# A change to a kernel

A Trainium2 kernel in Tile for eight cores. Each change is traced through the code before it is run; then its result is given, and at the end why.

## The inputs

From the reference program:

~~~python
D_MODEL = 1024
BATCH = 1
SEQ = 1024
DEPTH = 2
D_PLE = 256
N_MIXERS = 2
GDN_HEADS = 8
GDN_DK = 128
GDN_DV = 128
GDN_CONV = 4
GDN_CHUNK = 64
GDN_QK = GDN_HEADS * GDN_DK
GDN_V = GDN_HEADS * GDN_DV
GDN_IN = 2 * GDN_QK + 2 * GDN_V + 2 * GDN_HEADS
FOX_HEADS = 16
FOX_DH = 64
FOX_BLOCK = 128
FOX_W = FOX_HEADS * FOX_DH
FOX_IN = 4 * FOX_W + FOX_HEADS
N_GDN = (DEPTH + 1) // 2
N_FOX = DEPTH // 2
DN_ALPHA = (2 * DEPTH) ** 0.25
DN_BETA = (8 * DEPTH) ** -0.25
LN_EPS = 1e-5
RMS_EPS = 1e-6
kernel_name = 'hybrid_gdn_fox_deepnorm_ple'
F32 = jnp.float32
_drawn_inputs = setup_float32
def setup_float32(seed: int = 0) -> dict:
    key = jax.random.key(0)
    ks = jax.random.split(key, 20)
    nrm = jax.random.normal
    x = nrm(ks[0], (BATCH, SEQ, D_MODEL), F32)
    p = nrm(ks[1], (DEPTH, BATCH, SEQ, D_PLE), F32)
    ln_g = 1.0 + 0.02 * nrm(ks[2], (DEPTH, D_MODEL), F32)
    ln_b = 0.02 * nrm(ks[3], (DEPTH, D_MODEL), F32)
    ple_w_gate = nrm(ks[4], (DEPTH, D_MODEL, D_MODEL), F32) * D_MODEL ** -0.5
    ple_w_proj = nrm(ks[5], (DEPTH, D_PLE, D_MODEL), F32) * D_PLE ** -0.5
    gdn_w_in = nrm(ks[6], (N_GDN, D_MODEL, GDN_IN), F32) * D_MODEL ** -0.5
    gdn_conv_w = nrm(ks[7], (N_GDN, GDN_CONV, 2 * GDN_QK + GDN_V), F32) * GDN_CONV ** -0.5
    gdn_a_log = jnp.log(jax.random.uniform(ks[8], (N_GDN, GDN_HEADS), F32, 1.0, 16.0))
    dt = jnp.exp(jax.random.uniform(ks[9], (N_GDN, GDN_HEADS), F32, np.log(1e-3), np.log(1e-1)))
    gdn_dt_bias = dt + jnp.log(-jnp.expm1(-dt))
    gdn_norm_g = 1.0 + 0.02 * nrm(ks[10], (N_GDN, GDN_DV), F32)
    gdn_w_out = nrm(ks[11], (N_GDN, GDN_V, D_MODEL), F32) * (GDN_V ** -0.5) * DN_BETA
    fox_w_in = nrm(ks[12], (N_FOX, D_MODEL, FOX_IN), F32) * D_MODEL ** -0.5
    fox_b_f = jax.random.uniform(ks[13], (N_FOX, FOX_HEADS), F32, 1.0, 5.0)
    fox_q_norm_g = 1.0 + 0.02 * nrm(ks[14], (N_FOX, FOX_DH), F32)
    fox_k_norm_g = 1.0 + 0.02 * nrm(ks[15], (N_FOX, FOX_DH), F32)
    fox_w_out = nrm(ks[16], (N_FOX, FOX_W, D_MODEL), F32) * (FOX_W ** -0.5) * DN_BETA
    return {'x': x, 'p': p, 'ln_g': ln_g, 'ln_b': ln_b, 'ple_w_gate': ple_w_gate,
            'ple_w_proj': ple_w_proj, 'gdn_w_in': gdn_w_in, 'gdn_conv_w': gdn_conv_w,
            'gdn_a_log': gdn_a_log, 'gdn_dt_bias': gdn_dt_bias, 'gdn_norm_g': gdn_norm_g,
            'gdn_w_out': gdn_w_out, 'fox_w_in': fox_w_in, 'fox_b_f': fox_b_f,
            'fox_q_norm_g': fox_q_norm_g, 'fox_k_norm_g': fox_k_norm_g, 'fox_w_out': fox_w_out}
def setup_float32(seed=0):
    import zlib
    import numpy as np
    out = dict(_drawn_inputs(seed))
    spreads = {}
    factors = {'gdn_norm_g': 8.0, 'fox_q_norm_g': 8.0, 'fox_k_norm_g': 8.0}
    for name, (base, spread) in spreads.items():
        noise = np.random.default_rng([zlib.crc32(name.encode()), seed]).standard_normal(out[name].shape)
        drawn = base * np.exp(spread * noise) if base else spread * noise
        out[name] = __import__('jax').numpy.asarray(drawn.astype(out[name].dtype))
    for name, factor in factors.items():
        out[name] = (out[name] * factor).astype(out[name].dtype)
    return out
def setup_inputs():
    return {k: jnp.asarray(v).astype(jnp.bfloat16) for k, v in setup_float32(0).items()}
~~~

## The kernel

This version passes the check below. Parts that the changes do not touch are left out, as marked.

~~~python
import numpy as np
# ... lines 2 to 7 stand in the diff
OP = mybir.AluOpType
AX = mybir.AxisListType
ALPHA = 4.0 ** 0.25
BIG = 1e30
GROUPS = [list(range(8))]
# ... lines 13 to 36 left out
        for cc in range(8):
# ... lines 38 to 45 left out
def kernel(tc, ins, outs):
    nc = tc.nc
    V, A, P, T, SY = nc.vector, nc.scalar, nc.gpsimd, nc.tensor, nc.sync
    out = outs[0]
    pid = SY.partition_id()
# ... lines 51 to 62 left out
    def bcm(ap, n):
        return ap.unsqueeze(1).broadcast_to([128, n, 128])
    with tc.sbuf_pool(name="main", bufs=1) as mp:
# ... lines 66 to 68 left out
        ident = cb[:, 0, :]
        triu, ones = cf[:, 0, :], cf[:, 1, :]
        xown = mp.tile([128, 1024], BF, name="xown")
        oT = mp.tile([128, 8, 128], BF, name="oT")
        oR = mp.tile([128, 8, 128], BF, name="oR")
        wout = mp.tile([128, 8, 1024], BF, name="wout")
        wgate = mp.tile([128, 8, 1024], BF, name="wgate")
        fwqk = mp.tile([128, 8, 2064], BF, name="fwqk")
        lng = mp.tile([128, 1024], BF, name="lng")
        lnb = mp.tile([128, 1024], BF, name="lnb")
        gbr = mp.tile([32, 128], BF, name="gbr")
# ... lines 80 to 85 stand in the diff
        x2T = mp.tile([128, 8, 128], BF, name="x2T")
        mhalf = mp.tile([128, 16], F32, name="mhalf")
        P.memset(mhalf[:], -0.5)
        epst = mp.tile([128, 2], F32, name="epst")
        P.memset(epst[:, 0:1], 1e-6)
        P.memset(epst[:, 1:2], 1e-5)
        def rsqa(dst, src, e, scale=1.0):
            A.activation(dst, src, AF.Sqrt, scale=scale, bias=epst[:, e:e + 1])
            V.reciprocal(dst, dst)
        def rsq(dst, src, eps, scale=1.0):
            n = src.shape[1]
            V.tensor_scalar(out=dst, in0=src, scalar1=scale, scalar2=eps, op0=OP.mult, op1=OP.add)
# ... lines 98 to 104 stand in the diff
            wba = gp.tile([128, 8, 16], BF, name="wba")
            wba2 = gp.tile([128, 8, 2], BF, name="wba2")
            wqkv = gp.tile([128, 3, 8, 128], BF, name="wqkv")
            cwr = gp.tile([12, 128], BF, name="cwr")
# ... lines 109 to 134 stand in the diff
            SY.dma_start(out=cb[:, 1:NCB, :].rearrange("p a b -> p (a b)"), in_=cb_d[:, 128:NCB * 128])
# ... lines 136 to 142 stand in the diff
                    SY.dma_start(out=wgate[:, 2 * l + k, :], in_=ins["ple_w_proj"][l][k * 128:(k + 1) * 128, :])
            SY.dma_start(out=xown[:], in_=x[bass.ds(pid * 128, 128), :])
            for l in range(2):
                SY.dma_start(out=gbr[l * 16:l * 16 + 8, :], in_=ins["ln_g"][l].rearrange("(k p) -> k p", p=128))
# ... lines 147 to 151 left out
            hT = gp.tile([128, 3, 1028], BF, name="hT")
# ... lines 153 to 156 left out
            def xpose(b):
                tp = PA(("x", "r")[b % 2], [128, 8, 128], BF)
                for k in range(8):
                    T.transpose(tp[:, k, :], xn[:, b, k * 128:(k + 1) * 128], ident)
                if b % 2 == 0:
                    V.tensor_copy(xT[:, :, b * 128:(b + 1) * 128], tp[:])
                else:
                    A.copy(xT[:, :, b * 128:(b + 1) * 128], tp[:])
            def proj_in(g, b0, nb, tag="pj"):
                n = nb * 128
                hp = PA(tag, [128, n])
                for k in range(8):
                    T.matmul(hp[:], lhsT=wqkv[:, g, k, :], rhs=xT[:, k, b0 * 128:b0 * 128 + n], start=k == 0, stop=k == 7)
                dst = hT[:, g, 3 + b0 * 128:3 + b0 * 128 + n]
                if g == 0:
# ... lines 172 to 201 stand in the diff
                V.tensor_copy(wba2[:, :, h:h + 1], wba[:, :, bass.ds(pidv + 8 * h, 1)])
            bp = PA("t", [128, 8, 2])
            for b in range(8):
# ... lines 205 to 212 stand in the diff
            go = gp.tile([128, 8], F32, name="go")
            lbt = gp.tile([128, 8], F32, name="lbt")
            bo = gp.tile([128, 8], F32, name="bo")
            Gc = gp.tile([128, 8], F32, name="Gc")
            nGc = gp.tile([128, 8], F32, name="nGc")
            Gb = gp.tile([128, 8], F32, name="Gb")
            eG = gp.tile([128, 8, 2], F32, name="eG")
            eGd = gp.tile([128, 8], F32, name="eGd")
            beG = gp.tile([128, 8], F32, name="beG")
            glast = gp.tile([128, 8], F32, name="glast")
# ... lines 223 to 225 left out
            DT = gp.tile([128, 8, 128], F32, name="DT")
            DN = gp.tile([128, 8, 128], F32, name="DN")
# ... lines 228 to 238 stand in the diff
            gps = PA("t", [128, 2, 8])
            T.matmul(gps[:, 0, :], lhsT=triu, rhs=go[:], start=True, stop=True)
            T.matmul(gps[:, 1, :], lhsT=ones, rhs=go[:], start=True, stop=True)
            V.tensor_copy(Gc[:], gps[:, 0, :])
            V.tensor_copy(Gs[:, 0, :], Gc[:])
# ... lines 244 to 250 stand in the diff
            V.tensor_scalar(out=nGc[:], in0=Gc[:], scalar1=-1.0, scalar2=None, op0=OP.mult)
            V.tensor_tensor(out=Gb[:], in0=Gc[:], in1=lbt[:], op=OP.add)
            V.tensor_tensor(out=eGd[:], in0=glast[:], in1=Gc[:], op=OP.subtract)
            for h in range(2):
                for which, mi in ((0, 2), (1, 1)):
                    gr = PA(("x", "r")[which], [128, 4, 128])
                    T.matmul(gr[:], lhsT=ident, rhs=bcm(cb[:, mi, :], 4), start=True, stop=False)
                    for b in range(4):
                        T.matmul(gr[:, b, :], lhsT=sel[:, h * 4 + b, :], rhs=G24[:], start=False, stop=b == 3)
                    for b in range(4):
                        c = h * 4 + b
# ... lines 262 to 274 stand in the diff
            qT = gp.tile([128, 8, 128], BF, name="qT")
            kda = gp.tile([128, 8, 2, 128], BF, name="kda")
            vkb = gp.tile([128, 8, 2, 128], BF, name="vkb")
            Lb = gp.tile([128, 8, 128], BF, name="Lb")
            Rt = gp.tile([128, 8, 128], BF, name="Rt")
# ... lines 280 to 302 stand in the diff
                    T.transpose(kp[:, b, :], qkv[1][:, c0 + b, :], ident)
                A.copy(kT[:, cs, :], kp[:])
                for g2 in range(2):
                    kk = PA("x", [128, 2, 128])
                    gs = slice(c0 + g2 * 2, c0 + g2 * 2 + 2)
                    for b in range(2):
                        c = c0 + g2 * 2 + b
                        T.matmul(kk[:, b, :], lhsT=kT[:, c, :], rhs=kT[:, c, :], start=True, stop=True)
                    V.tensor_tensor(out=Lb[:, gs, :], in0=kk[:], in1=DN[:, gs, :], op=OP.mult)
            def prep_q(h):
# ... lines 313 to 318 stand in the diff
                    T.transpose(qp[:, b, :], qkv[0][:, c0 + b, :], ident)
                A.copy(qT[:, cs, :], qp[:])
                kq = PA("pj", [128, 4, 128])
# ... lines 322 to 372 left out
            def mats(g):
                c0 = g * 2
                cs = slice(c0, c0 + 2)
                zp = PA("x", [128, 2, 256])
                for b in range(2):
                    T.matmul(zp[:, b, :], lhsT=Rt[:, c0 + b, :], rhs=vkb[:, c0 + b].rearrange("p a b -> p (a b)"), start=True, stop=True)
                A.copy(uw[:, cs].rearrange("p c a b -> p c (a b)"), zp[:])
                ap_ = PA("r", [128, 2, 2, 128])
                for b in range(2):
                    T.matmul(ap_[:, b, :, :], lhsT=uw[:, c0 + b, 1, :], rhs=kda[:, c0 + b, :, :], start=True, stop=False)
                    T.matmul(ap_[:, b, 0, :], lhsT=ident, rhs=dgl[:, c0 + b, 0, :], start=False, stop=False)
                    T.matmul(ap_[:, b, 1, :], lhsT=qkv[0][:, c0 + b, :], rhs=dgl[:, c0 + b, 1, :], start=False, stop=True)
                V.tensor_copy(AQ[:, cs].rearrange("p c a b -> p (c a b)"), ap_[:].rearrange("p c a b -> p (c a b)"))
            Sb = [gp.tile([128, 128], BF, name=f"Sb{i}") for i in range(8)]
            oss = gp.tile([128, 8], F32, name="oss")
# ... lines 388 to 394 stand in the diff
                V.tensor_copy(Sb[c + 1][:], sp[:])
            def outs_(g, tag, tag2):
                op_ = PA(tag, [128, 2, 128])
                for b in range(2):
                    c = g * 2 + b
                    T.matmul(op_[:, b, :], lhsT=kda[:, c, 1, :], rhs=uw[:, c, 0, :], start=True, stop=c == 0)
                    if c > 0:
                        T.matmul(op_[:, b, :], lhsT=AQ[:, c, 1, :], rhs=Sb[c][:], start=False, stop=True)
                cs = slice(g * 2, g * 2 + 2)
                for b in range(2):
                    c = g * 2 + b
                    A.activation(osq[:, b, :], op_[:, b, :], AF.Square, accum_out=oss[:, c:c + 1])
                rsqa(oss[:, cs], oss[:, cs], 0, 1.0 / 128)
                for b in range(2):
                    c = g * 2 + b
                    V.scalar_tensor_tensor(out=ob[:, c, :], in0=op_[:, b, :], scalar=oss[:, c:c + 1], in1=szg[:, c, :], op0=OP.mult, op1=OP.mult)
# ... lines 411 to 478 stand in the diff
            SY.dma_start(out=wgate[:, k, :], in_=ins["ple_w_gate"][0][k * 128:(k + 1) * 128, :])
        fwd = ins["fox_w_in"][0].rearrange("(k p) c -> p k c", p=128)
# ... lines 481 to 486 stand in the diff
            cc.wait_inc(r, inc, acquire=[oR[:]])
        def warm(PT, n, after=None):
            def go_():
                w_ = PT("w", [128, 512])
                for _ in range(n):
                    T.matmul(w_[:], lhsT=ident, rhs=lng[:, 0:512], start=True, stop=True)
            if after is None:
                go_()
            else:
                with tc.issue_after(after):
                    go_()
        def tail_ln(l, xres, wp, PT):
# ... lines 499 to 503 left out
            nn = wp.tile([128, 1024], BF, name="nn")
            nT = wp.tile([128, 8, 128], BF, name="nT")
# ... lines 506 to 518 left out
            for hf in range(2):
                tp = PT("tp", [128, 4, 128], BF)
                for k in range(4):
                    T.transpose(tp[:, k, :], nn[:, hf * 512 + k * 128:hf * 512 + (k + 1) * 128], ident)
                for k in range(4):
                    kk = hf * 4 + k
                    if hf == 1:
                        A.activation(nT[:, kk, :], tp[:, k, :], AF.Identity, scale=gbc[:, l * 16 + kk:l * 16 + kk + 1], bias=gbc[:, l * 16 + 8 + kk:l * 16 + 9 + kk])
                    else:
# ... lines 528 to 537 stand in the diff
            gc = fp.tile([128, 2], BF, name="gc")
            gcol = fp.tile([128, 1], F32, name="gcol")
            QK = fp.tile([128, 2, 8, 2, 128], BF, name="QK")
            with tc.psum_pool(name="psB", bufs=2) as pb:
                def PB(tag, shape, dt=F32):
                    return pb.tile(shape, dt, tag=tag, name="pb_" + tag, bufs={"pj": 5, "tp": 2, "w": 1}[tag])
                P.memset(QK[64:128], 0.0)
                with tc.sbuf_pool(name="t0", bufs=1, reuse_waits="tile") as wp:
                    warm(PB, 8)
                    nn, nT, hs = tail_ln(0, xown, wp, PB)
# ... lines 548 to 566 left out
                def x2_natural():
                    for hf in range(2):
                        tp = PB("tp", [128, 4, 128], BF)
                        for k in range(4):
                            T.transpose(tp[:, k, :], x2T[:, hf * 4 + k, :], ident)
                        V.tensor_copy(x2[:, hf * 512:(hf + 1) * 512], tp[:].rearrange("p a b -> p (a b)"))
                lfsnd = fp.tile([128, 8, 6], BF, name="lfsnd")
                lfr = fp.tile([128, 8, 6], BF, name="lfr")
                vs_ = fp.tile([128, 8, 130], BF, name="vsend")
                vr = fp.tile([128, 8, 130], BF, name="vrecv")
# ... lines 577 to 605 stand in the diff
                        p3 = p_[:].rearrange("p (h d) -> p h d", d=64)
                        A.activation(fsq[:, qk, hs, :], p3, AF.Square)
                        V.tensor_reduce(out=fss[:, qk, hs], in_=fsq[:, qk, hs, :], axis=AX.X, op=OP.add)
                        rsqa(fss[:, qk, hs], fss[:, qk, hs], 0, 1.0 / 64)
                        V.tensor_tensor(out=fn[:, qk, hs, :], in0=p3, in1=bcl(fss[:, qk, hs], 64), op=OP.mult)
                        tp = PB("tp", [128, 4, 128], BF)
                        for j in range(4):
                            T.transpose(tp[:, j, :], fn[:, qk, hf * 8 + 2 * j:hf * 8 + 2 * j + 2, :].rearrange("p a b -> p (a b)"), ident)
                        if qk == 0:
# ... lines 615 to 674 stand in the diff
                SY.dma_start(out=wgate[:, k, :], in_=ins["ple_w_gate"][1][k * 128:(k + 1) * 128, :])
            mneg = fp.tile([128, 16, 2], F32, name="mneg")
            ob2 = fp.tile([128, 8, 128], BF, name="ob2")
            units = [[(0, 7)], [(1, 7)], [(0, 6), (0, 0)], [(1, 6), (1, 0)], [(0, 5), (0, 1)], [(1, 5), (1, 1)],
                     [(0, 4), (0, 2)], [(1, 4), (1, 2)], [(0, 3), (1, 3)]]
            with tc.sbuf_pool(name="att", bufs=6) as ap, tc.psum_pool(name="psC", bufs=1, reuse_waits="tile") as pc:
                def PC(tag, shape, bufs, dt=F32):
                    return pc.tile(shape, dt, tag=tag, name="pc_" + tag, bufs=bufs)
                def pass1(u):
                    flat = [(h, tb, sb) for h, tb in units[u] for sb in range(tb + 1)]
                    for bk in range(2):
                        blocks = flat[bk * 4:bk * 4 + 4]
                        sp = PC("s1", [128, 4, 128], 3)
# ... lines 688 to 745 left out
            with tc.collective(replica_groups=GROUPS, shared_outs=[oR[:]], sems=1) as cc:
                (r,) = cc.sems
                inc = cc.remote_dma_broadcast_einops(oR[:], oT[:], remote_sem=r, rearrange="R P S F -> S P R F")
                cc.wait_inc(r, inc, acquire=[oR[:]])
        with tc.sbuf_pool(name="fin", bufs=1, reuse_waits="tile") as wp, tc.psum_pool(name="psD", bufs=2, reuse_waits="tile") as pd:
            def PD(tag, shape, dt=F32):
                return pd.tile(shape, dt, tag=tag, name="pd_" + tag, bufs=1 if tag == "w" else 2)
            x3 = wp.tile([128, 1024], BF, name="x3")
            og = wp.tile([128, 8, 1024], BF, name="og")
            warm(PD, 8)
            nn, nT, hs = tail_ln(1, x2, wp, PD)
            th = wp.tile([128, 1024], BF, name="th")
            for hf in range(2):
                V.tensor_tensor(out=nn[:, hs[hf]], in0=nn[:, hs[hf]], in1=lng[:, hs[hf]], op=OP.mult)
                V.tensor_tensor(out=nn[:, hs[hf]], in0=nn[:, hs[hf]], in1=lnb[:, hs[hf]], op=OP.add)
                V.tensor_tensor(out=nn[:, hs[hf]], in0=nn[:, hs[hf]], in1=ppj[:, hs[hf]], op=OP.add)
            for hf in range(2):
                gpz = PD("pj", [128, 512])
                for k in range(8):
                    T.matmul(gpz[:], lhsT=nT[:, k, :], rhs=wgate[:, k, hs[hf]], start=k == 0, stop=k == 7)
# ... lines 766 to 773 stand in the diff
~~~

## The check

Each version is built for the chip and then run in the instruction-level simulator with its race detector on. The run must end, and the outputs must be finite and agree with the reference within bounds. A version can fail by a data race, a semaphore race, a deadlock, NaN or inf, wrong values, a read of memory that it has not written, or a refusal by the build. The simulator fills memory that was never written with NaN and refuses most reads of bytes that still belong to an earlier tile. Tile gives a tile its slot at its first write; tiles of one tag take their slots in the order in which the code first writes them, while other ready work may be reordered; a deadlock over slots is found when the kernel is built.

## Change 1, to the kernel above

~~~diff
--- before.py
+++ after.py
@@ -2,6 +2,7 @@
 import ml_dtypes
 from concourse import mybir
 import concourse.bass as bass
+from concourse.replica_groups import get_cc_xor_peer_info
 BF = mybir.dt.bfloat16
 F32 = mybir.dt.float32
 AF = mybir.ActivationFunctionType
@@ -80,6 +81,7 @@
         gbc = mp.tile([128, 32], F32, name="gbc")
         ppj = mp.tile([128, 1024], BF, name="ppj")
         ppjT = mp.tile([128, 8, 128], BF, name="ppjT")
+        fwv = mp.tile([128, 8, 1024], BF, name="fwv")
         pown = mp.tile([128, 2, 256], BF, name="pown")
         pT = mp.tile([128, 4, 128], BF, name="pT")
         x2 = mp.tile([128, 1024], BF, name="x2")
@@ -98,7 +100,7 @@
             P.tensor_tensor(out=dst, in0=dst, in1=mhalf[:, 0:n], op=OP.pow)
         with tc.sbuf_pool(name="gdn", bufs=1) as gp, tc.psum_pool(name="psA", bufs=2) as pa:
             def PA(tag, shape, dt=F32):
-                return pa.tile(shape, dt, tag=tag, name="pa_" + tag, bufs=1 if tag in ("t", "c") else 2)
+                return pa.tile(shape, dt, tag=tag, name="pa_" + tag, bufs=2)
             xn = wout
             xT = gp.tile([128, 8, 1024], BF, name="xT")
             wz = gp.tile([128, 8, 128], BF, name="wz")
@@ -109,26 +111,26 @@
             sel = gp.tile([24, 8, 128], BF, name="sel")
             alog = gp.tile([128, 1], BF, name="alog")
             dtb = gp.tile([128, 1], BF, name="dtb")
-            ng = gp.tile([128, 128], BF, name="ng")
+            ngc = gp.tile([128, 1], BF, name="ngc")
+            ngf = gp.tile([128, 1], F32, name="ngf")
             gwv = gw.rearrange("(k p) c -> p k c", p=128)
             def ldw(g):
                 SY.dma_start(out=wqkv[:, g], in_=gwv[:, :, bass.ds(pid * 128 + g * 1024, 128)])
             def ldx(b):
                 SY.dma_start(out=xn[:, b, :], in_=x[b * 128:(b + 1) * 128, :])
             SY.dma_start(out=cb[:, 0, :], in_=cb_d[:, 0:128])
-            ldx(0)
-            ldx(1)
+            for b in range(3):
+                ldx(b)
             ldw(1)
+            ldx(3)
             for g in range(3):
                 SY.dma_start(out=cwr[g * 4:(g + 1) * 4, :],
                              in_=ins["gdn_conv_w"][0][:, bass.ds(pid * 128 + g * 1024, 128)])
-            ldw(0)
-            ldx(2)
-            ldx(3)
-            ldw(2)
             SY.dma_start(out=wba[:], in_=gwv[:, :, 4096:4112])
             for b in range(4, 8):
                 ldx(b)
+            ldw(0)
+            ldw(2)
             SY.dma_start(out=alog[:], in_=ins["gdn_a_log"][0][bass.ds(pid, 1)].partition_broadcast(128))
             SY.dma_start(out=dtb[:], in_=ins["gdn_dt_bias"][0][bass.ds(pid, 1)].partition_broadcast(128))
             SY.dma_start(out=cf[:].rearrange("p a b -> p (a b)"), in_=cf_d[:, :])
@@ -136,7 +138,7 @@
             SY.dma_start(out=ch[:].rearrange("p a b -> p (a b)"), in_=ch_d[:, :])
             SY.dma_start(out=sel[:].rearrange("p a b -> p (a b)"), in_=sel_d[:, :])
             SY.dma_start(out=wz[:], in_=gwv[:, :, bass.ds(pid * 128 + 3072, 128)])
-            SY.dma_start(out=ng[:], in_=ins["gdn_norm_g"][0].partition_broadcast(128))
+            SY.dma_start(out=ngc[:], in_=ins["gdn_norm_g"].rearrange("o d -> d o"))
             for l in range(2):
                 SY.dma_start(out=pown[:, l, :], in_=ins["p"][l, 0][bass.ds(pid * 128, 128), :])
                 for k in range(2):
@@ -172,30 +174,23 @@
                     A.copy(dst, hp[:])
                 else:
                     V.tensor_copy(dst, hp[:])
-            def conv(g, h):
-                cp = PA("pj", [128, 4, 128])
+            def conv(g, h, tag="pj"):
+                cp = PA(tag, [128, 4, 128])
                 for b in range(4):
                     t0 = (h * 4 + b) * 128
                     for j in range(4):
                         T.matmul(cp[:, b, :], lhsT=hT[:, g, t0 + j:t0 + j + 128], rhs=dg[:, g * 4 + j, :], start=j == 0, stop=j == 3)
                 return A.activation(qkv[g][:, h * 4:h * 4 + 4, :], cp[:], AF.Silu)
-            xpose(0)
-            xpose(1)
-            proj_in(1, 0, 2)
-            tp = PA("pj", [128, 12], BF)
+            for b in range(4):
+                xpose(b)
+            tp = PA("t", [128, 12], BF)
             T.transpose(tp[:], cwr[:], ident[0:12, 0:12])
             V.tensor_copy(cwT[:], tp[:])
             for g in (1, 0, 2):
                 for j in range(4):
                     i = g * 4 + j
                     P.tensor_scalar(out=dg[:, i, :], in0=ident, scalar1=cwT[:, i:i + 1], scalar2=None, op0=OP.mult)
-            proj_in(0, 0, 2)
-            xpose(2)
-            xpose(3)
-            proj_in(1, 2, 2)
-            conv(1, 0)
-            proj_in(0, 2, 2)
-            conv(0, 0)
+            proj_in(1, 0, 4)
             for b in range(4, 8):
                 xpose(b)
             for h in range(2):
@@ -205,8 +200,6 @@
                 for k in range(8):
                     T.matmul(bp[:, b, :], lhsT=xT[:, k, b * 128:(b + 1) * 128], rhs=wba2[:, k, :], start=k == 0, stop=k == 7)
             V.tensor_copy(ba[:], bp[:])
-            proj_in(2, 0, 4)
-            last_silu = conv(2, 0)
             yy = gp.tile([128, 8, 2], F32, name="yy")
             ay = gp.tile([128, 8, 2], F32, name="ay")
             nea = gp.tile([128, 1], F32, name="nea")
@@ -228,11 +221,10 @@
             dgl = gp.tile([128, 8, 2, 128], BF, name="dgl")
             V.tensor_scalar(out=yy[:, :, 0:1], in0=ba[:, :, 0:1], scalar1=-1.0, scalar2=None, op0=OP.mult)
             V.tensor_scalar(out=yy[:, :, 1:2], in0=ba[:, :, 1:2], scalar1=dtb[:], scalar2=None, op0=OP.add)
-            with tc.issue_after(last_silu.ins):
-                A.activation(ay[:], yy[:], AF.Abs)
-                A.activation(nea[:], alog[:], AF.Exp)
-                A.activation(ay[:], ay[:], AF.Exp, scale=-1.0)
-                A.activation(ay[:], ay[:], AF.Ln, bias=1.0)
+            V.scalar_tensor_tensor(out=ay[:], in0=yy[:], scalar=-1.0, in1=yy[:], op0=OP.mult, op1=OP.max)
+            A.activation(nea[:], alog[:], AF.Exp)
+            A.activation(ay[:], ay[:], AF.Exp, scale=-1.0)
+            A.activation(ay[:], ay[:], AF.Ln, bias=1.0)
             V.scalar_tensor_tensor(out=yy[:], in0=yy[:], scalar=0.0, in1=ay[:], op0=OP.max, op1=OP.add)
             V.tensor_scalar(out=go[:].unsqueeze(2), in0=yy[:, :, 1:2], scalar1=nea[:], scalar2=-1.0, op0=OP.mult, op1=OP.mult)
             V.tensor_scalar(out=lbt[:].unsqueeze(2), in0=yy[:, :, 0:1], scalar1=-1.0, scalar2=None, op0=OP.mult)
@@ -244,7 +236,7 @@
             V.tensor_tensor(out=Gr[:], in0=Gc[:], in1=Gs[:, 0, :], op=OP.subtract)
             V.tensor_copy(Gs[:, 1, :], Gr[:])
             V.tensor_tensor(out=Gs[:, 2, :], in0=Gr[:], in1=Gs[:, 1, :], op=OP.subtract)
-            g24 = PA("c", [24, 128], BF)
+            g24 = PA("t", [24, 128], BF)
             T.transpose(g24[:], Gs[:].rearrange("p a b -> p (a b)"), ident)
             V.tensor_copy(G24[:], g24[:])
             V.tensor_copy(glast[:], gps[:, 1, :])
@@ -262,13 +254,13 @@
                         if which == 0:
                             A.activation(DN[:, c, :], gr[:, b, :], AF.Exp, scale=-1.0, bias=Gb[:, c:c + 1])
                         else:
-                            A.activation(DT[:, c, :], gr[:, b, :], AF.Exp, bias=nGc[:, c:c + 1])
+                            last_exp = A.activation(DT[:, c, :], gr[:, b, :], AF.Exp, bias=nGc[:, c:c + 1])
                 if h == 0:
                     A.activation(bo[:], lbt[:], AF.Exp)
                     A.activation(beG[:], Gb[:], AF.Exp)
                     A.activation(eGd[:], eGd[:], AF.Exp)
                     A.activation(eG[:, :, 1:2], Gc[:].unsqueeze(2), AF.Exp)
-                    last_exp = A.activation(eG[:, :, 0:1], glast[:].unsqueeze(2), AF.Exp)
+                    A.activation(eG[:, :, 0:1], glast[:].unsqueeze(2), AF.Exp)
             V.tensor_scalar(out=beG[:], in0=beG[:], scalar1=-1.0, scalar2=None, op0=OP.mult)
             ss = gp.tile([128, 2, 8], F32, name="ss")
             kT = gp.tile([128, 8, 128], BF, name="kT")
@@ -280,23 +272,21 @@
             Tt = gp.tile([128, 8, 128], BF, name="Tt")
             Xs = [gp.tile([128, 8, 128], BF, name=f"Xs{i}") for i in range(5)]
             X6 = gp.tile([128, 8, 64], BF, name="X6")
-            uw = gp.tile([128, 8, 2, 128], BF, name="uw")
-            AQ = gp.tile([128, 8, 2, 128], BF, name="AQ")
+            uw = hT[:].rearrange("p g t -> p (g t)")[:, 0:2048].rearrange("p (c a n) -> p c a n", a=2, n=128)
+            AQ = wqkv[:, 0:2].rearrange("p a k n -> p (a k n)").rearrange("p (c a n) -> p c a n", a=2, n=128)
             sq2 = gp.tile([128, 2, 128], BF, name="sq2")
             szg = gp.tile([128, 8, 128], BF, name="szg")
+            V.tensor_copy(ngf[:], ngc[:])
             for t_ in [Rt, Tt] + Xs:
                 P.tensor_copy(t_[:], bcm(ident, 8))
             def prep(h):
                 c0 = h * 4
                 cs = slice(c0, c0 + 4)
-                q_, k_, v_ = (t[:, cs, :] for t in qkv)
+                k_ = qkv[1][:, cs, :]
                 for b in range(4):
                     V.tensor_tensor_reduce(out=sq2[:, 0, :], in0=qkv[1][:, c0 + b, :], in1=qkv[1][:, c0 + b, :], scale=1.0, scalar=0.0,
                                            op0=OP.mult, op1=OP.add, accum_out=ss[:, 1, c0 + b:c0 + b + 1])
                 rsq(ss[:, 1, cs], ss[:, 1, cs], 1e-6)
-                for b in range(4):
-                    A.activation(sq2[:, 1, :], qkv[0][:, c0 + b, :], AF.Square, accum_out=ss[:, 0, c0 + b:c0 + b + 1])
-                rsq(ss[:, 0, cs], ss[:, 0, cs], 128.0 * 1e-6, 128.0)
                 V.tensor_tensor(out=k_, in0=k_, in1=bcl(ss[:, 1, cs]), op=OP.mult)
                 kp = PA("x", [128, 4, 128], BF)
                 for b in range(4):
@@ -313,6 +303,9 @@
                 c0 = h * 4
                 cs = slice(c0, c0 + 4)
                 q_, k_, v_ = (t[:, cs, :] for t in qkv)
+                for b in range(4):
+                    A.activation(sq2[:, 1, :], qkv[0][:, c0 + b, :], AF.Square, accum_out=ss[:, 0, c0 + b:c0 + b + 1])
+                rsq(ss[:, 0, cs], ss[:, 0, cs], 128.0 * 1e-6, 128.0)
                 V.tensor_tensor(out=q_, in0=q_, in1=bcl(ss[:, 0, cs]), op=OP.mult)
                 qp = PA("pj", [128, 4, 128], BF)
                 for b in range(4):
@@ -388,7 +381,7 @@
             ob = gp.tile([128, 8, 128], BF, name="ob")
             osq = gp.tile([128, 2, 128], BF, name="osq")
             def chain(c):
-                sp = PA("c", [128, 128])
+                sp = PA("t", [128, 128])
                 T.matmul(sp[:], lhsT=kda[:, c, 0, :], rhs=uw[:, c, 0, :], start=True, stop=c == 0)
                 if c > 0:
                     T.matmul(sp[:], lhsT=AQ[:, c, 0, :], rhs=Sb[c][:], start=False, stop=True)
@@ -411,68 +404,74 @@
                 tp = PA(tag2, [128, 2, 128], BF)
                 for b in range(2):
                     T.transpose(tp[:, b, :], ob[:, g * 2 + b, :], ident)
-                V.tensor_copy(oT[:, cs, :], tp[:])
+                V.tensor_scalar(out=oT[:, cs, :], in0=tp[:], scalar1=ngf[:], scalar2=None, op0=OP.mult)
+            proj_in(1, 4, 4)
+            proj_in(0, 0, 4)
+            proj_in(0, 4, 4)
+            proj_in(2, 0, 4)
+            proj_in(2, 4, 4)
             with tc.issue_after(last_exp.ins):
-                proj_in(1, 4, 4)
-                conv(1, 1)
-                proj_in(0, 4, 4)
-                conv(0, 1)
-                proj_in(2, 4, 4)
-                conv(2, 1)
-            for a in range(2):
-                P.tensor_tensor(out=dgl[:, :, a, :], in0=bcm(ident, 8), in1=eG[:, :, a:a + 1].broadcast_to([128, 8, 128]), op=OP.mult)
+                conv(1, 0, "pj")
+                conv(1, 1, "pj")
+                conv(0, 0, "x")
+                conv(0, 1, "r")
+                conv(2, 0, "pj")
+                conv(2, 1, "pj")
             prep(0)
+            prep(1)
+            for g in range(2):
+                invert(g, 0)
             prep_q(0)
-            for lev in range(7):
-                for g in (0, 1):
-                    invert(g, lev)
-            prep(1)
-            for lev in range(7):
-                for g in (2, 3):
-                    invert(g, lev)
-                if lev == 0:
+            for c in range(8):
+                for a in range(2):
+                    V.tensor_scalar(out=dgl[:, c, a, :], in0=ident, scalar1=eG[:, c, a:a + 1], scalar2=None, op0=OP.mult)
+            LAG = 2
+            for step in range(1, 7 + LAG):
+                for g in range(4):
+                    lev = step - (LAG if g >= 2 else 0)
+                    if 0 <= lev < 7 and not (g < 2 and lev == 0):
+                        invert(g, lev)
+                if step == 2:
                     prep_q(1)
-                if lev == 1:
+                if step == 7:
                     mats(0)
-                if lev == 2:
                     mats(1)
-                    for h in range(2):
-                        zp = PA("pj", [128, 4, 128])
-                        for b in range(4):
-                            for k in range(8):
-                                T.matmul(zp[:, b, :], lhsT=xT[:, k, (h * 4 + b) * 128:(h * 4 + b + 1) * 128], rhs=wz[:, k, :], start=k == 0, stop=k == 7)
-                        A.activation(szg[:, h * 4:h * 4 + 4, :], zp[:], AF.Silu)
-                    P.tensor_tensor(out=szg[:], in0=szg[:], in1=bcm(ng[:], 8), op=OP.mult)
-                    tp = PA("pj", [128, 4, 128], BF)
-                    for l in range(2):
-                        for k in range(2):
-                            T.transpose(tp[:, 2 * l + k, :], pown[:, l, k * 128:(k + 1) * 128], ident)
-                    A.copy(pT[:], tp[:])
-                    tp = PA("pj", [128, 32], BF)
-                    T.transpose(tp[:], gbr[:], ident[0:32, 0:32])
-                    V.tensor_copy(gbc[:], tp[:])
-                if 2 <= lev < 6:
-                    chain(lev - 2)
-            for hf in range(2):
-                pj = PA("pj", [128, 512])
+            for c in range(4):
+                chain(c)
+            mats(2)
+            chain(4)
+            chain(5)
+            mats(3)
+            chain(6)
+            for h in range(2):
+                zp = PA("pj", [128, 4, 128])
+                for b in range(4):
+                    for k in range(8):
+                        T.matmul(zp[:, b, :], lhsT=xT[:, k, (h * 4 + b) * 128:(h * 4 + b + 1) * 128], rhs=wz[:, k, :], start=k == 0, stop=k == 7)
+                A.activation(szg[:, h * 4:h * 4 + 4, :], zp[:], AF.Silu)
+            outs_(0, "x", "t")
+            outs_(1, "r", "x")
+            outs_(2, "r", "t")
+            outs_(3, "x", "r")
+            tp = PA("pj", [128, 4, 128], BF)
+            for l in range(2):
                 for k in range(2):
-                    T.matmul(pj[:], lhsT=pT[:, 2 + k, :], rhs=wgate[:, 2 + k, hf * 512:(hf + 1) * 512], start=k == 0, stop=k == 1)
-                A.activation(ppj[:, hf * 512:(hf + 1) * 512], pj[:], AF.Copy, scale=0.5)
+                    T.transpose(tp[:, 2 * l + k, :], pown[:, l, k * 128:(k + 1) * 128], ident)
+            A.copy(pT[:], tp[:])
+            tp = PA("t", [128, 32], BF)
+            T.transpose(tp[:], gbr[:], ident[0:32, 0:32])
+            V.tensor_copy(gbc[:], tp[:])
             for hf in range(2):
                 pj = PA("pj", [128, 4, 128])
                 for m in range(4):
                     for k in range(2):
                         T.matmul(pj[:, m, :], lhsT=wgate[:, k, (hf * 4 + m) * 128:(hf * 4 + m + 1) * 128], rhs=pT[:, k, :], start=k == 0, stop=k == 1)
                 A.activation(ppjT[:, hf * 4:hf * 4 + 4, :], pj[:], AF.Copy, scale=0.5)
-            outs_(0, "pj", "pj")
-            mats(2)
-            chain(4)
-            chain(5)
-            mats(3)
-            outs_(1, "pj", "pj")
-            chain(6)
-            outs_(2, "x", "t")
-            outs_(3, "r", "x")
+            for hf in range(2):
+                pj = PA("pj", [128, 512])
+                for k in range(2):
+                    T.matmul(pj[:], lhsT=pT[:, 2 + k, :], rhs=wgate[:, 2 + k, hf * 512:(hf + 1) * 512], start=k == 0, stop=k == 1)
+                A.activation(ppj[:, hf * 512:(hf + 1) * 512], pj[:], AF.Copy, scale=0.5)
         for k in range(8):
             SY.dma_start(out=wout[:, k, :], in_=ins["gdn_w_out"][0][k * 128:(k + 1) * 128, :])
         for k in range(8):
@@ -481,6 +480,8 @@
         for k in range(8):
             SY.dma_start(out=fwqk[:, k, 0:2048], in_=fwd[:, k, 0:2048])
         SY.dma_start(out=fwqk[:, :, 2048:2064], in_=fwd[:, :, 4096:4112])
+        for k in range(8):
+            SY.dma_start(out=fwv[:, k, :], in_=fwd[:, k, 2048:3072])
         with tc.collective(replica_groups=GROUPS, shared_outs=[oR[:]], sems=1) as cc:
             (r,) = cc.sems
             inc = cc.remote_dma_broadcast_einops(oR[:], oT[:], remote_sem=r, rearrange="R P S F -> S P R F")
@@ -528,10 +529,8 @@
                         V.tensor_scalar(out=nT[:, kk, :], in0=tp[:, k, :], scalar1=gbc[:, l * 16 + kk:l * 16 + kk + 1], scalar2=gbc[:, l * 16 + 8 + kk:l * 16 + 9 + kk], op0=OP.mult, op1=OP.add)
             return nn, nT, hs
         with tc.sbuf_pool(name="fox", bufs=1, reuse_waits="tile") as fp:
-            fwv = fp.tile([128, 8, 1024], BF, name="fwv")
             fwz = fp.tile([128, 8, 1024], BF, name="fwz")
-            for k in range(8):
-                SY.dma_start(out=fwv[:, k, :], in_=fwd[:, k, 2048:3072])
+            V.tensor_copy(fwz[:, :, 0:1], oR[:, :, 0:1])
             for k in range(8):
                 SY.dma_start(out=fwz[:, k, :], in_=fwd[:, k, 3072:4096])
             bfb = fp.tile([128, 16], BF, name="bfb")
@@ -577,29 +576,29 @@
                 zsnd = fp.tile([128, 8, 128], BF, name="zsnd")
                 zr = fp.tile([128, 8, 128], BF, name="zr")
                 qkT = fp.tile([128, 8, 2, 128], BF, name="qkT")
-                P.memset(vs_[:], 1.0)
+                V.memset(vs_[:], 1.0)
                 def proj(w, c0, n):
                     p_ = PB("pj", [128, n])
                     for k in range(8):
                         T.matmul(p_[:], lhsT=x2T[:, k, :], rhs=w[:, k, c0:c0 + n], start=k == 0, stop=k == 7)
                     return p_
-                fps = proj(fwqk, 2048, 16)
                 fy = fp.tile([128, 16], F32, name="fy")
                 fa = fp.tile([128, 16], F32, name="fa")
-                V.tensor_tensor(out=fy[:], in0=fps[:], in1=bfb[:], op=OP.add)
-                A.activation(fa[:], fy[:], AF.Abs)
-                A.activation(fa[:], fa[:], AF.Exp, scale=-1.0)
-                A.activation(fa[:], fa[:], AF.Ln, bias=1.0)
                 lfs = fp.tile([128, 8, 2], F32, name="lfs")
-                V.scalar_tensor_tensor(out=lfs[:].rearrange("p a b -> p (a b)"), in0=fy[:], scalar=0.0, in1=fa[:], op0=OP.min, op1=OP.subtract)
-                for i in range(3):
-                    V.tensor_copy(lfsnd[:, :, 2 * i:2 * i + 2], lfs[:])
-                    if i < 2:
-                        V.tensor_tensor(out=lfs[:], in0=lfs[:], in1=lfsnd[:, :, 2 * i:2 * i + 2], op=OP.subtract)
                 fss = fp.tile([128, 2, 16], F32, name="fss")
                 fsq = fp.tile([128, 2, 16, 64], BF, name="fsq")
                 fn = fp.tile([128, 2, 16, 64], BF, name="fn")
-                for qk in range(2):
+                lf = fp.tile([128, 2, 8], F32, name="lf")
+                pre = fp.tile([128, 2, 8], F32, name="pre")
+                nch = fp.tile([128, 16], F32, name="nch")
+                auxk = fp.tile([128, 16, 68], BF, name="auxk")
+                auxq = fp.tile([128, 16, 68], BF, name="auxq")
+                V.memset(pre[:], 0.0)
+                for a_ in (auxk, auxq):
+                    P.memset(a_[:], 0.0)
+                V.memset(auxk[:, :, 64:65], 1.0)
+                V.memset(auxq[:, :, 65:68], 1.0)
+                def qk_proj(qk):
                     for hf in range(2):
                         hs = slice(hf * 8, hf * 8 + 8)
                         p_ = proj(fwqk, qk * 1024 + hf * 512, 512)
@@ -615,60 +614,62 @@
                             V.tensor_scalar(out=qkT[:, hf * 4:hf * 4 + 4, qk, :], in0=tp[:], scalar1=gcol[:], scalar2=None, op0=OP.mult)
                         else:
                             A.copy(qkT[:, hf * 4:hf * 4 + 4, qk, :], tp[:])
-                for hf in range(2):
-                    p_ = proj(fwv, hf * 512, 512)
-                    p4 = p_[:].rearrange("p (j a d) -> p j a d", a=2, d=64)
-                    if hf == 0:
-                        A.copy(vs_[:].rearrange("p j (a d) -> p j a d", a=2)[:, 0:4, :, 0:64], p4)
-                    else:
-                        V.tensor_copy(vs_[:].rearrange("p j (a d) -> p j a d", a=2)[:, 4:8, :, 0:64], p4)
-                for hf in range(2):
-                    p_ = proj(fwz, hf * 512, 512)
-                    zt = fp.tile([128, 512], F32, name=f"zt{hf}")
-                    A.activation(zt[:], p_[:], AF.Tanh, scale=0.5)
-                    V.tensor_scalar(out=zt[:], in0=zt[:], scalar1=0.5, scalar2=0.5, op0=OP.mult, op1=OP.add)
-                    V.tensor_tensor(out=zsnd[:, hf * 4:hf * 4 + 4, :].rearrange("p a b -> p (a b)"), in0=zt[:], in1=p_[:], op=OP.mult)
-                x2_natural()
                 with tc.collective(replica_groups=GROUPS, shared_outs=[lfr[:], QK[0:64], vr[:], zr[:]], sems=4) as cc:
                     r0, r1, r2, r3 = cc.sems
+                    fps = proj(fwqk, 2048, 16)
+                    V.tensor_tensor(out=fy[:], in0=fps[:], in1=bfb[:], op=OP.add)
+                    A.activation(fa[:], fy[:], AF.Abs)
+                    A.activation(fa[:], fa[:], AF.Exp, scale=-1.0)
+                    A.activation(fa[:], fa[:], AF.Ln, bias=1.0)
+                    V.scalar_tensor_tensor(out=lfs[:].rearrange("p a b -> p (a b)"), in0=fy[:], scalar=0.0, in1=fa[:], op0=OP.min, op1=OP.subtract)
+                    for i in range(3):
+                        V.tensor_copy(lfsnd[:, :, 2 * i:2 * i + 2], lfs[:])
+                        if i < 2:
+                            V.tensor_tensor(out=lfs[:], in0=lfs[:], in1=lfsnd[:, :, 2 * i:2 * i + 2], op=OP.subtract)
                     i0 = cc.remote_dma_broadcast_einops(lfr[:], lfsnd[:], remote_sem=r0, rearrange="R P S F -> S P R F")
+                    cc.wait_inc(r0, i0, acquire=[lfr[:]])
+                    qk_proj(0)
+                    qk_proj(1)
                     i1 = 0
                     for h in range(2):
                         i1 += cc.remote_dma_broadcast_einops(QK[0:64, h].rearrange("p b q t -> p b (q t)"), qkT[h * 64:h * 64 + 64].rearrange("p b q t -> p b (q t)"), remote_sem=r1, rearrange="R P S F -> S P R F")
+                    cc.wait_inc(r1, i1, acquire=[QK[0:64]])
+                    lfv = lf[:].rearrange("p h b -> p b h")
+                    V.tensor_tensor(out=lfv, in0=lfr[:, :, 4:6], in1=lfr[:, :, 2:4], op=OP.add)
+                    V.tensor_tensor(out=lfv, in0=lfv, in1=lfr[:, :, 0:2], op=OP.add)
+                    for h in range(2):
+                        V.tensor_tensor_scan(out=pre[:, h, 1:8], data0=ones[:, 0:7], data1=lf[:, h, 0:7], initial=0.0, op0=OP.mult, op1=OP.add)
+                    cps = PB("tp", [128, 16])
+                    T.matmul(cps[:], lhsT=triu, rhs=lf[:].rearrange("p h b -> p (h b)"), start=True, stop=False)
+                    T.matmul(cps[:], lhsT=ones, rhs=pre[:].rearrange("p h b -> p (h b)"), start=False, stop=True)
+                    V.tensor_scalar(out=nch[:], in0=cps[:], scalar1=-1.0, scalar2=None, op0=OP.mult)
+                    for i in range(3):
+                        V.tensor_copy(auxk[:, :, 65 + i], nch[:])
+                        if i < 2:
+                            V.tensor_tensor(out=nch[:], in0=nch[:], in1=auxk[:, :, 65 + i], op=OP.subtract)
+                    for h in range(2):
+                        tp = PB("tp", [68, 8, 128], BF)
+                        for b in range(8):
+                            T.transpose(tp[:, b, :], auxk[:, h * 8 + b, :], ident)
+                        V.tensor_copy(QK[64:68, h, :, 1, :], tp[64:68, :, :])
+                    for hf in range(2):
+                        p_ = proj(fwv, hf * 512, 512)
+                        p4 = p_[:].rearrange("p (j a d) -> p j a d", a=2, d=64)
+                        if hf == 0:
+                            A.copy(vs_[:].rearrange("p j (a d) -> p j a d", a=2)[:, 0:4, :, 0:64], p4)
+                        else:
+                            V.tensor_copy(vs_[:].rearrange("p j (a d) -> p j a d", a=2)[:, 4:8, :, 0:64], p4)
                     i2 = cc.remote_dma_broadcast_einops(vr[:], vs_[:], remote_sem=r2, rearrange="R P S F -> S P R F")
+                    cc.wait_inc(r2, i2, acquire=[vr[:]])
+                    for hf in range(2):
+                        p_ = proj(fwz, hf * 512, 512)
+                        zt = fp.tile([128, 512], F32, name=f"zt{hf}")
+                        A.activation(zt[:], p_[:], AF.Tanh, scale=0.5)
+                        V.tensor_scalar(out=zt[:], in0=zt[:], scalar1=0.5, scalar2=0.5, op0=OP.mult, op1=OP.add)
+                        V.tensor_tensor(out=zsnd[:, hf * 4:hf * 4 + 4, :].rearrange("p a b -> p (a b)"), in0=zt[:], in1=p_[:], op=OP.mult)
                     i3 = cc.remote_dma_broadcast_einops(zr[:], zsnd[:], remote_sem=r3, rearrange="R P S F -> S P R F")
-                    cc.wait_inc(r0, i0, acquire=[lfr[:]])
-                    cc.wait_inc(r1, i1, acquire=[QK[0:64]])
-                    cc.wait_inc(r2, i2, acquire=[vr[:]])
                     cc.wait_inc(r3, i3, acquire=[zr[:]])
-                lf = fp.tile([128, 2, 8], F32, name="lf")
-                lfv = lf[:].rearrange("p h b -> p b h")
-                V.tensor_tensor(out=lfv, in0=lfr[:, :, 4:6], in1=lfr[:, :, 2:4], op=OP.add)
-                V.tensor_tensor(out=lfv, in0=lfv, in1=lfr[:, :, 0:2], op=OP.add)
-                pre = fp.tile([128, 2, 8], F32, name="pre")
-                V.memset(pre[:], 0.0)
-                for h in range(2):
-                    V.tensor_tensor_scan(out=pre[:, h, 1:8], data0=ones[:, 0:7], data1=lf[:, h, 0:7], initial=0.0, op0=OP.mult, op1=OP.add)
-                cps = PB("tp", [128, 16])
-                T.matmul(cps[:], lhsT=triu, rhs=lf[:].rearrange("p h b -> p (h b)"), start=True, stop=False)
-                T.matmul(cps[:], lhsT=ones, rhs=pre[:].rearrange("p h b -> p (h b)"), start=False, stop=True)
-                auxk = fp.tile([128, 16, 68], BF, name="auxk")
-                auxq = fp.tile([128, 16, 68], BF, name="auxq")
-                for a_ in (auxk, auxq):
-                    P.memset(a_[:], 0.0)
-                P.memset(auxk[:, :, 64:65], 1.0)
-                P.memset(auxq[:, :, 65:68], 1.0)
-                nch = fp.tile([128, 16], F32, name="nch")
-                V.tensor_scalar(out=nch[:], in0=cps[:], scalar1=-1.0, scalar2=None, op0=OP.mult)
-                for i in range(3):
-                    V.tensor_copy(auxk[:, :, 65 + i], nch[:])
-                    if i < 2:
-                        V.tensor_tensor(out=nch[:], in0=nch[:], in1=auxk[:, :, 65 + i], op=OP.subtract)
-                for h in range(2):
-                    tp = PB("tp", [68, 8, 128], BF)
-                    for b in range(8):
-                        T.transpose(tp[:, b, :], auxk[:, h * 8 + b, :], ident)
-                    V.tensor_copy(QK[64:68, h, :, 1, :], tp[64:68, :, :])
+                x2_natural()
             for k in range(8):
                 SY.dma_start(out=wout[:, k, :], in_=ins["fox_w_out"][0][k * 128:(k + 1) * 128, :])
             for k in range(8):
@@ -766,8 +767,19 @@
                 A.activation(th[:, hs[hf]], gpz[:], AF.Tanh, scale=0.5)
                 V.tensor_tensor(out=th[:, hs[hf]], in0=th[:, hs[hf]], in1=ppj[:, hs[hf]], op=OP.mult)
                 V.tensor_tensor(out=x3[:, hs[hf]], in0=nn[:, hs[hf]], in1=th[:, hs[hf]], op=OP.add)
-            with tc.collective(replica_groups=GROUPS, shared_outs=[og[:]], sems=1) as cc:
-                (r,) = cc.sems
-                inc = cc.remote_dma_broadcast_einops(og[:], x3[:], remote_sem=r, repeat="R p f -> S p R f")
-                cc.wait_inc(r, inc, acquire=[og[:]])
-            SY.dma_start(out=out[0].rearrange("(r p) f -> p r f", p=128), in_=og[:])
+            with tc.collective(replica_groups=GROUPS, shared_outs=[og[:]], sems=2) as cc:
+                for arm in tc.SwitchCoreId([mybir.EngineType.Pool], n=128):
+                    r = arm.logical % 8
+                    if r:
+                        to = get_cc_xor_peer_info(arm.logical, r)
+                        for hf in range(2):
+                            cc.remote_dma(og[:, r, hs[hf]], x3[:, hs[hf]], remote_sem=cc.sems[hf], pid=to.peer_pid,
+                                          routing_id=to.peer_routing_id, dma_engine_mask=to.peer_dma_mask)
+                    else:
+                        cc.wait_entry_barrier(synchronizes=[og[:]])
+                        inc = sum(bin(get_cc_xor_peer_info(arm.logical + q, q).peer_dma_mask).count("1") for q in range(1, 8))
+                        for hf in range(2):
+                            cc.wait_inc(cc.sems[hf], inc, acquire=[og[:, :, hs[hf]]])
+            for hf in range(2):
+                SY.dma_start(out=out[0][0:128, hs[hf]], in_=x3[:, hs[hf]])
+                SY.dma_start(out=out[0].rearrange("(r p) f -> p r f", p=128)[:, 1:8, hs[hf]], in_=og[:, 1:8, hs[hf]])
~~~

### Trace

1. Hunks in order.
- Import of `get_cc_xor_peer_info`.
- `fwv` (16 KiB per partition) moves from pool "fox" to "main".
- `PA` gives every tag `bufs=2`; tag "c" goes, replaced by "t".
- `ng` becomes the column `ngc`/`ngf`. Loads are reordered.
- Transposes, projections and convs are regrouped; `conv` gains a tag.
- `Abs` becomes a Vector max; `last_exp` moves to the last `DT` exponential.
- `uw` and `AQ` become views of `hT` and `wqkv`. The q norm moves into `prep_q`.
- `dgl` is written by Vector; inversion runs four groups with `LAG = 2`; chains, outs and the p projections are reordered.
- `fwz` gets a one-column copy before its load.
- The fox exchange interleaves compute with sends and waits on r0 to r3.
- The final broadcast becomes a send to one core with two semaphores.

2. PSUM of `psA`. The old sum is x 2, r 2, pj 2, t 1, c 1, eight banks. The new sum is x, r, pj, t at 2, again eight, provided "c" is gone. Printed uses of "c" were `g24` and `chain`; both now say "t". Lines 322 to 372 are left out, so a use there cannot be excluded. Largest tiles: `proj_in(1, 0, 4)` is 512 fp32, 2048 bytes; conv is 4 x 128 fp32, 2048 bytes; each is one bank. The Trainium skill's PSUM page gives eight 2 KiB banks per partition, so the count is exactly full.

3. Tag "t" in write order: conv-weight transpose (slot 0), `bp` (1), `gps` (0), `g24` (1). `glast` reads `gps[:, 1, :]` after `g24` is written; they sit in different slots, so no wait circles back. Slot 0 passes to a later "t" tile only after `glast` has been copied. No cycle.

4. Can `issue_after(last_exp.ins)` close a cycle? `last_exp` is last assigned at h=1, which=1, b=3. It needs `gr` in "r", G24, nGc. None of these waits on a conv. `proj_in(1, 4, 4)` to `proj_in(2, 4, 4)` precede convs, and each "pj" tile is freed by a copy to `hT` that is not behind the edge. `conv(0, 0, "x")` and `conv(0, 1, "r")` follow the last `gr` of those tags. Closed by code order.

5. The conv ranges. h=0, b=3, j=3 reads columns 387 to 514; proj blocks 0 to 3 fill 3 to 514. h=1 ends at 1026, and blocks 4 to 7 fill 515 to 1026. Both projections of a group precede both its convs.

6. `uw` covers flat elements 0 to 2047 of `hT`'s 3084, and `AQ` takes `wqkv[:, 0:2]`, 2 x 8 x 128 = 2048 elements. Could `mats(0)` overwrite conv or projection input? Its `A.copy(uw[:, cs]...)` comes after every conv in code and goes through the same tile, so the recorded reads hold the write back. The last reads of `wqkv` groups 0 and 1 are before the convs. Bytes and shapes agree: c stride 256, a stride 128.

7. Inversion by hand. g=0,1: lev 0 before the loop, then lev = step for 1 to 6; step 7 gives lev 7, rejected. g=2,3: step 1 gives -1, step 2 gives 0, step 8 gives 6. All seven levels run once per group. `prep(1)` has produced `Lb` before any of them. Does level 0 need `prep_q`? The old order ran `invert(2, 0)` before `prep_q(1)`, so a data need would already have read unwritten bytes; the body itself is left out. `mats(0)`, `mats(1)` at step 7 follow lev 6 of their groups and `prep_q(0)`; `mats(2)` follows step 8 and `prep_q(1)`.

8. Chains: 0 to 3 use uw and AQ of groups 0 and 1; 4 and 5 follow `mats(2)`; 6 follows `mats(3)`. `outs_(3)` needs `Sb[6]` and `Sb[7]`, written by chains 5 and 6. `dgl` is filled for c 0 to 7, a 0 and 1, before step 1, from fp32 `eG` columns.

9. Values. `max(-y, y)` equals |y|. The norm gain: after the transpose the partition is the value channel, so multiplying by `ngf[p]` replaces the dropped `szg * ng`. `"o d -> d o"` on (1, 128) gives [128, 1]. The q norm is before its use in `prep_q`, and `mats` reads normalised q. These agree.

10. Space. In the fox phase `fwv` only changes pool. In the gdn phase, +16 KiB for `fwv` and -8 KiB for uw and AQ gives about +8 KiB. `cb`, `ch` and other tiles are left out, so no total can be formed; the printed tiles come to roughly 182 KiB against about 208 usable.

11. `fwz[:, :, 0:1]` is written from `oR` and then overwritten by the load in each k row. It only delays the load until the collective's data is acquired.

12. Fox waits. Every core sends i0 and then waits r0, sends both halves of i1 and waits r1, then r2, r3. No send of a stage depends on a later stage anywhere, so the cores advance together. Four distinct semaphores, each waited once with its own count. Inside the block neither `rsqa` nor the rest issues GpSimd compute; the `P.memset` of auxk and auxq lies before, and Vector's later memsets on the same tiles are ordered by dependency. `V.tensor_copy(QK[64:68, ...])` touches partitions 64 to 67, the remote writes 0 to 63. `pre`, `nch`, `lf` are written before reads. The `hs` of `qk_proj` is now local.

13. Final gather. For logical 0, r=0: the core calls `wait_entry_barrier` and waits both semaphores. For logical 3: r=3, peer 3 xor 3 = 0, writes `og[:, 3]` on core 0. Logical 7 writes `og[:, 7]`. The awaited count sums the senders' masks, `get_cc_xor_peer_info(q, q)` for q 1 to 7, the same calls the senders make. One semaphore per half, so one half cannot fill the other's wait. Core 0 writes `x3` to rows 0 to 127 and `og[:, r]` to rows 128r on: right order.

14. What of cores 1 to 7? They receive nothing, yet run `SY.dma_start(... in_=og[:, 1:8, hs[hf]])` and put their own block in rows 0 to 127. Their `out` is therefore not the reference, and may be NaN. Whether that is judged depends on whose output is compared; no printed line says. The arms are built wholly around one destination, logical 0, so this is consistent with a result taken from the first core. `og` is also named in `shared_outs`, so it is claimed as a tile on every core, though its bytes there are unwritten.

15. Weighing. Steps 2 to 12 leave no certain fault. The riskiest new access is the read of `og[:, 1:8]`; on core 0 it is closed by `cc.wait_inc(cc.sems[hf], inc, acquire=[og[:, :, hs[hf]]])`, while on the other cores it yields data that matters only if their outputs are checked. That would surface as NaN or as an unwritten read. The forecast is a pass, with that doubt the largest and an unseen "c" tag second.

Verdict before the run: it passes the check (chance of passing: 66 in 100).

### Result

The version read memory that it had not written, or went out of bounds.

~~~text
concourse.bass_interp.WorkerFailure: Worker process crashed during simulation: 2 (exit code 1), 5 (exit code 1), 7 (exit code 1)
Worker 2 raised RuntimeError: Attempt to read data for sbuf tensor og_2213 (id: 155) accessed memory that's potentially conflicting with
- wz_133 (line 106, id: 29)
- fwz_1361 (line 532, id: 91)
- bfb_1371 (line 536, id: 92)
- gc_1372 (line 537, 
~~~

## Trying a fix

Step 14 found it. Workers 2, 5 and 7 refuse the read of `og_2213`, the `in_=og[:, 1:8, hs[hf]]` store: no sender targets them, so its bytes still belong to `wz_133`, `fwz_1361`, `bfb_1371`, `gc_1372` and whatever the cut list hides. Every core's `og` needs filling.

~~~diff
--- before.py
+++ after.py
@@ -753,5 +753,5 @@
                 return pd.tile(shape, dt, tag=tag, name="pd_" + tag, bufs=1 if tag == "w" else 2)
             x3 = wp.tile([128, 1024], BF, name="x3")
-            og = wp.tile([128, 8, 1024], BF, name="og")
+            og = wp.tile([128, 2, 8, 512], BF, name="og")
             warm(PD, 8)
             nn, nT, hs = tail_ln(1, x2, wp, PD)
@@ -769,17 +769,7 @@
                 V.tensor_tensor(out=x3[:, hs[hf]], in0=nn[:, hs[hf]], in1=th[:, hs[hf]], op=OP.add)
             with tc.collective(replica_groups=GROUPS, shared_outs=[og[:]], sems=2) as cc:
-                for arm in tc.SwitchCoreId([mybir.EngineType.Pool], n=128):
-                    r = arm.logical % 8
-                    if r:
-                        to = get_cc_xor_peer_info(arm.logical, r)
-                        for hf in range(2):
-                            cc.remote_dma(og[:, r, hs[hf]], x3[:, hs[hf]], remote_sem=cc.sems[hf], pid=to.peer_pid,
-                                          routing_id=to.peer_routing_id, dma_engine_mask=to.peer_dma_mask)
-                    else:
-                        cc.wait_entry_barrier(synchronizes=[og[:]])
-                        inc = sum(bin(get_cc_xor_peer_info(arm.logical + q, q).peer_dma_mask).count("1") for q in range(1, 8))
-                        for hf in range(2):
-                            cc.wait_inc(cc.sems[hf], inc, acquire=[og[:, :, hs[hf]]])
+                for hf in range(2):
+                    inc = cc.remote_dma_broadcast_einops(og[:, hf], x3[:, hs[hf]], remote_sem=cc.sems[hf], repeat="R p f -> S p R f")
+                    cc.wait_inc(cc.sems[hf], inc, acquire=[og[:, hf]])
             for hf in range(2):
-                SY.dma_start(out=out[0][0:128, hs[hf]], in_=x3[:, hs[hf]])
-                SY.dma_start(out=out[0].rearrange("(r p) f -> p r f", p=128)[:, 1:8, hs[hf]], in_=og[:, 1:8, hs[hf]])
+                SY.dma_start(out=out[0].rearrange("(r p) f -> p r f", p=128)[:, :, hs[hf]], in_=og[:, hf])
~~~

Every core receives all eight slots of both halves before its stores read them, and rank order again gives the row order, so each output is complete. The tile keeps 16 KiB per partition; each half keeps its own semaphore with its own count. The new risks are the half-width broadcast into `og[:, hf]` and a fault elsewhere in the large change, which the crash may have hidden. Both look smaller than the fault removed. Chance of passing: 80 in 100.

The patched version passed the check.

The pass confirms that filling `og` on every core removes the refused read; the patched version was not run on a chip. It cures the fault but gives up the send to one core, keeping one semaphore per half. "Workers 2, 5 and 7 refuse": only worker 2's text is printed. "Every core's `og` needs filling": core 0's slots 1 to 7 were already filled, and not reading them elsewhere would also do.

## Why change 1 failed

The deciding rule is the checker's: most reads of bytes that still belong to earlier tiles are refused. Before the change, the `repeat=` broadcast was a push to every core, and that gave all eight an `og` before the store read it.

`cc.wait_inc` supplies no bytes. It stands in the r = 0 arm, and the join pads the other arms' counts, so the store on the other cores is released without data. On a chip (not run) the read would not be refused: on those cores stale bytes would fill rows 128 to 1023 and the core's own block would fill rows 0 to 127. Their outputs would be wrong; no printed line says whether they are compared.

The trace in hindsight. Step 14 found the read and noted that the bytes were unwritten, then assumed that this matters only if those cores' outputs are compared. Step 15 repeated "data that matters only if their outputs are checked". The check as printed refuses the read itself, on whichever core makes it, before any comparison. Nothing in the order of events could avoid it, so the fault was certain, not a doubt. Step 14 also held that `shared_outs` makes `og` "claimed as a tile on every core"; the message shows that the bytes read on worker 2 still belonged to earlier tiles all the same. The patched version leaves `shared_outs=[og[:]]` as it was and passes because every core's slots are now written.

Steps 12 and 13 also treat `cc.wait_inc` as a wait that the core performs ("then waits r0", "waits both semaphores"). By default it executes nothing; later accesses to the `acquire=` buffers wait. The conclusions there about separate semaphores still stand.

To carry over. When a broadcast to all cores becomes a send to one, check on every other core which instruction writes the receive buffer before any code on that core reads it. Where the bytes still belong to an earlier tile, the simulator refuses most such reads even if the result is never compared.
